# A change to a kernel

A Trainium2 kernel in Tile. Each change is traced through the code before it is run; then its result is given, and at the end why.

## The inputs

From the reference program:

~~~python
D_MODEL = 2048
BATCH = 1
SEQ = 256
DEPTH = 2
N_A_LAYERS = DEPTH // 2
N_B_LAYERS = DEPTH - N_A_LAYERS
SSM_EXPAND = 2
D_INNER = SSM_EXPAND * D_MODEL
SSM_HEAD_DIM = 64
SSM_HEADS = D_INNER // SSM_HEAD_DIM
SSM_GROUPS = 8
SSM_HEADS_PER_GROUP = SSM_HEADS // SSM_GROUPS
SSM_STATE = 128
CONV_K = 4
SSD_CHUNK = 256
CONV_DIM = D_INNER + 2 * SSM_GROUPS * SSM_STATE
A_IN_DIM = D_INNER + CONV_DIM + SSM_HEADS
GNORM_GROUPS = SSM_GROUPS
ATT_HEADS = 16
ATT_HEAD_DIM = D_MODEL // ATT_HEADS
ATT_WIDTH = ATT_HEADS * ATT_HEAD_DIM
B_IN_DIM = 2 * ATT_WIDTH
KV_DIM = 2 * ATT_WIDTH
MOBA_BLOCK = 256
MOBA_TOPK = 3
Q_CHUNK = 32
ROPE_THETA = 10000.0
EPS = 1e-5
kernel_name = "yoco_mamba2_moba_hybrid"
_drawn_inputs = setup_inputs
def setup_inputs(seed: int = 0) -> dict:
    key = jax.random.key(seed)
    ks = jax.random.split(key, 20)
    f32 = jnp.float32
    def nrm(k, shape, scale):
        return jax.random.normal(k, shape, f32) * scale
    def gain(k, shape):
        return 1.0 + 0.01 * jax.random.normal(k, shape, f32)
    dt = jnp.exp(jax.random.uniform(ks[5], (N_A_LAYERS, SSM_HEADS), f32)
                 * (math.log(0.1) - math.log(0.001)) + math.log(0.001))
    dt_bias = dt + jnp.log(-jnp.expm1(-dt))
    return {
        "x": jax.random.normal(ks[0], (BATCH, SEQ, D_MODEL), f32),
        "a_norm_g": gain(ks[1], (N_A_LAYERS, D_MODEL)),
        "a_w_in": nrm(ks[2], (N_A_LAYERS, D_MODEL, A_IN_DIM), D_MODEL ** -0.5),
        "a_conv_w": nrm(ks[3], (N_A_LAYERS, CONV_K, CONV_DIM), CONV_K ** -0.5),
        "a_conv_b": nrm(ks[4], (N_A_LAYERS, CONV_DIM), 0.01),
        "a_dt_bias": dt_bias,
        "a_A_log": jnp.log(jax.random.uniform(ks[6], (N_A_LAYERS, SSM_HEADS), f32, 1.0, 16.0)),
        "a_D": 1.0 + 0.1 * jax.random.normal(ks[7], (N_A_LAYERS, SSM_HEADS), f32),
        "a_gnorm_g": gain(ks[8], (N_A_LAYERS, D_INNER)),
        "a_w_out": nrm(ks[9], (N_A_LAYERS, D_INNER, D_MODEL), D_INNER ** -0.5),
        "kv_norm_g": gain(ks[10], (D_MODEL,)),
        "w_kv": nrm(ks[11], (D_MODEL, KV_DIM), D_MODEL ** -0.5),
        "b_norm_g": gain(ks[12], (N_B_LAYERS, D_MODEL)),
        "b_w_in": nrm(ks[13], (N_B_LAYERS, D_MODEL, B_IN_DIM), D_MODEL ** -0.5),
        "b_w_out": nrm(ks[14], (N_B_LAYERS, ATT_WIDTH, D_MODEL), ATT_WIDTH ** -0.5),
        "final_norm_g": gain(ks[15], (D_MODEL,)),
    }
def setup_inputs(seed=0):
    import zlib
    import numpy as np
    out = dict(_drawn_inputs(seed))
    spreads = {}
    factors = {'a_norm_g': 5.022,
     'a_conv_b': 5.757,
     'a_gnorm_g': 7.993,
     'kv_norm_g': 8.0,
     'b_norm_g': 8.0,
     'final_norm_g': 166.176,
     'a_D': 12.813}
    for name, (base, spread) in spreads.items():
        noise = np.random.default_rng([zlib.crc32(name.encode()), seed]).standard_normal(out[name].shape)
        drawn = base * np.exp(spread * noise) if base else spread * noise
        out[name] = __import__('jax').numpy.asarray(drawn.astype(out[name].dtype))
    for name, factor in factors.items():
        out[name] = (out[name] * factor).astype(out[name].dtype)
    return out
~~~

## The kernel

This version passes the check below. Parts that the changes do not touch are left out, as marked.

~~~python
import math
from contextlib import ExitStack
import concourse.bass as bass
import concourse.tile as tile
from concourse import mybir
from concourse._compat import with_exitstack
from concourse.masks import make_identity
F32 = mybir.dt.float32
F32R = mybir.dt.float32r
I32 = mybir.dt.int32
AF = mybir.ActivationFunctionType
OP = mybir.AluOpType
P = 128
L = 256
D = 2048
DI = 4096
CONV = 6144
NIN = 10304
G = 8
NH = 16
NEG = -1.0e30
EPS = 1e-5
RAW_BUFS = 4
HI_BUFS = 5
LOOK = 3
MAIN_BANKS = 4
LAG = 1500.0
MARGIN = 750.0
MARGIN_PE = 3000.0
ORDER = "B0 d0 C0 x0 z0 x1 z1 z3 x2 B1 z2 x3 o0 o1 C1 x4 o2 z4 x5 z5 o3 x6 z6 o10 x7 o11 o12 o21 z7 o23 o13 o22 o20 p0 p1 p2 p3".split()
LOAD = 4700.0
WRITE = 5000.0
READ = 7000.0
CALM = 7000.0
STREAM = "z7"
LULL = 1500.0
CROSS = 180.0
class Slots:
    def __init__(self, pool, sizes, banks=None):
        self.pool, self.banks, self.held = pool, banks, {}
        self.shape = {t: shape for t, (shape, _) in sizes.items()}
        self.idle = {t: list(range(n)) for t, (_, n) in sizes.items()}
    def free(self, tag):
        return len(self.idle[tag])
    def make(self, tag, i):
        return self.pool.tile(self.shape[tag], F32, name=tag, tag=f"{tag}{i}", bufs=1)
    def take(self, tag):
        assert self.idle[tag], tag
        i = self.idle[tag].pop(0)
        t = self.make(tag, i)
        self.held[t.tensor.name, t.offset] = tag, i
        if self.banks is not None:
            self.banks.add(t.tensor.name)
        return t
    def give(self, key):
        tag, i = self.held.pop(key)
        self.idle[tag].append(i)
class Parts(Slots):
    def __init__(self, pool, tag, place, shape, n):
        super().__init__(pool, {tag: (shape, n)})
        self.place, self.n, self.tile = place, n, None
    def make(self, tag, i):
        if self.tile is None:
            rows, *cols = self.shape[tag]
            self.tile = self.pool.tile([rows, self.n, *cols], F32, name=tag, tag=self.place)
        return self.tile[:, i]
class Clock:
    def __init__(self):
        self.writes, self.reads, self.last, self.banks = {}, {}, 0.0, set()
    def part(self, a):
        if a.tensor.name in self.banks:
            return a.tensor.name, 0, 0
        row = a.ap[0][0]
        first = a.offset % row if row else a.offset
        return a.tensor.name, first, first + sum(step * (n - 1) for step, n in a.ap[1:])
    def after(self, log, part, engine):
        name, lo, hi = part
        return max([end + (engine.latency if by is engine else CROSS) for x, y, end, by in log.get(name, ())
                    if x <= hi and y >= lo], default=0.0)
    def put(self, log, part, end, engine):
        name, lo, hi = part
        log[name] = [e for e in log.get(name, ()) if e[0] < lo or e[1] > hi][-7:] + [(lo, hi, end, engine)]
class Paced:
    def __init__(self, clock, engine, cost, latency):
        self.clock, self.engine, self.cost, self.latency, self.ns = clock, engine, cost, latency, 0.0
    def __getattr__(self, name):
        call = getattr(self.engine, name)
        def run(out, *args, **kw):
            c = self.clock
            ins = [c.part(a) for a in (*args, *kw.values()) if isinstance(a, bass.AP)]
            to = c.part(out)
            start = max([self.ns, c.after(c.writes, to, self), c.after(c.reads, to, self)]
                        + [c.after(c.writes, i, self) for i in ins])
            self.ns = c.last = start + self.cost(name, out, args, kw)
            c.put(c.writes, to, self.ns, self)
            for i in ins:
                c.put(c.reads, i, self.ns, self)
            return call(out, *args, **kw)
        return run
class Side:
    def __init__(self, clock, engines):
        self.gens, self.clock, self.engines = [], clock, engines
    def add(self, gen, ready=None):
        self.gens.append([gen, ready, self.clock.last])
    def advance(self, entry):
        gen, ready, _ = entry
        if ready is not None and not ready():
            return 0
        before = [e.ns for e in self.engines]
        at = 0.0
        try:
            entry[1] = next(gen)
            if isinstance(entry[1], float):
                at, entry[1] = entry[1], None
        except StopIteration:
            self.gens.remove(entry)
        entry[2] = max([entry[2], at] + [e.ns for e, b in zip(self.engines, before) if e.ns > b])
        return 1
    def some(self, most):
        PE = self.engines[0]
        for entry in list(self.gens):
            if most <= 0 or any(e.ns > PE.ns + LAG for e in self.engines):
                return
            if entry[2] <= PE.ns - (MARGIN_PE if getattr(entry[1], "pe", False) else MARGIN):
                most -= self.advance(entry)
    def step(self):
        return sum([self.advance(entry) for entry in list(self.gens)])
@with_exitstack
def trunk_kernel(ctx: ExitStack, tc: tile.TileContext, x, params, heads, a_w_in, a_w_dt, a_w_out, w_kv, b_w_in,
                 b_w_out, final_norm_g, rope_cs, out):
    nc = tc.nc
    clock = Clock()
    def is_ap(v):
        return isinstance(v, bass.AP)
    def pe_cost(name, out, args, kw):
        n = math.prod(out.shape[1:])
        if name == "transpose":
            return n / 1.2
        if kw["rhs"].dtype == F32R:
            return n / 2.4 + 13.5
        return 4 * n / 2.4 * (0.56 if out.shape[0] == 64 else 1.02)
    def act_cost(name, out, args, kw):
        fixed = 50.0 if args[0].tensor.name in clock.banks else 93.0
        return math.prod(out.shape[1:]) / 1.2 + fixed + 94.0 * sum(
            is_ap(kw.get(k)) for k in ("scale", "bias", "accum_out"))
    def dve_cost(name, out, args, kw):
        n = max(math.prod(a.shape[1:]) for a in (out, *filter(is_ap, args)))
        scalars = {"tensor_scalar": args[1:3], "scalar_tensor_tensor": args[1:2]}.get(name, ())
        return n / 0.96 + 69.0 + 60.0 * sum(map(is_ap, scalars))
    PE = Paced(clock, nc.tensor, pe_cost, 0.0)
    ACT = Paced(clock, nc.scalar, act_cost, 143.0)
    DVE = Paced(clock, nc.vector, dve_cost, 127.0)
    POOL, SP = nc.gpsimd, nc.sync
    def dram(t, offset, ap):
        return bass.AP(tensor=t.tensor, offset=t.offset + offset, ap=ap)
    const = ctx.enter_context(tc.tile_pool(name="const", bufs=1))
    big = ctx.enter_context(tc.tile_pool(name="big", bufs=1))
    wts = ctx.enter_context(tc.tile_pool(name="wts", bufs=RAW_BUFS))
    hbm = ctx.enter_context(tc.tile_pool(name="hbm", bufs=1, space=bass.MemoryType.DRAM))
    psum = ctx.enter_context(tc.tile_pool(name="psum", bufs=1, space=bass.MemoryType.PSUM))
    scratch = ExitStack()
    work = scratch.enter_context(tc.tile_pool(name="ssd", bufs=2, reuse_waits="tile"))
    S = [Slots(work, {"T": ([P, 512], 2), "u": ([P, 4, L], 1), "xs": ([P, 4, L], 4), "xd": ([P, 2, 512], 1),
                      "cb": ([P, 384], 4), "em": ([P, 2, 384], 4), "z": ([P, 1024], 1)})]
    banks = Slots(psum, {"s": ([P, 512], 8 - MAIN_BANKS)}, clock.banks)
    spare = Parts(big, "U", "y5", [P, 1024], 2)
    B = {}
    ctx.enter_context(tc.manual_schedule())
    side = Side(clock, [PE, ACT, DVE])
    def of(tag):
        return next(s for s in (banks, S[0], spare) if tag in s.shape)
    def can(*tags):
        def ready():
            return all(of(t).free(t) >= tags.count(t) for t in tags)
        ready.pe = "s" in tags
        return ready
    def take(tag):
        return of(tag).take(tag)
    freed = []
    def give(*tiles):
        for t in tiles:
            key = t.tensor.name, t.offset
            freed.append((next(s for s in (banks, S[0], spare) if key in s.held), key, clock.last))
    def settle(until):
        for f in [f for f in freed if f[2] <= until]:
            f[0].give(f[1])
            freed.remove(f)
    def force(until):
        settle(math.inf)
        hurry[0] = True
        while not until():
            assert side.step(), "side work waits for itself"
            settle(math.inf)
        hurry[0] = False
    def some(most):
        settle(PE.ns - MARGIN)
        side.some(most)
    def copied(t, begin=0.0, issue=700.0):
        copies[0] = max(PE.ns, copies[0], begin) + issue
        clock.put(clock.writes, clock.part(t), copies[0] + READ, POOL)
        return copies[0] + READ
    hurry = [False]
    quiet = [0.0]
    def lull(more=0.0):
        return hurry[0] or PE.ns >= quiet[0] + more
    def begun_now(begin=0.0):
        quiet[0] = max(PE.ns, quiet[0], begin) + LULL
    def make_room(tag):
        force(can(tag))
    blocks = []
    def block(w, n, ks, operand, form, evac, key):
        blocks.append(dict(w=w, n=n, ks=ks, operand=operand, form=form, evac=evac, key=key))
    units = []
    def lay_out():
        for b in blocks:
            ks = b["ks"][::16 if b["form"] == "dt" else 2]
            if b["form"] == "rows":
                units.extend([(b, k, None) for k in ks[:3]] + [(b, k, j) for j in (0, 1) for k in ks[3:]])
            else:
                units.extend((b, k, None) for k in ks)
        def late(first, n, m):
            i = next(i for i, u in enumerate(units) if u[0] is first)
            p, q = units[i:i + n], units[i + n:i + 2 * n]
            units[i:i + 2 * n] = p[:n - m] + q[:n - m] + p[n - m:] + q[n - m:]
        late(blocks[n_out], 4, 2)
        late(blocks[n_fin], 8, 2)
    RAW, HI, LO = {}, {}, {}
    loads, copies, ended = [0.0], [0.0], {}
    def load(u):
        if u >= len(units) or units[u][2] == 1:
            return
        b, k, _ = units[u]
        if b["form"] == "dt":
            t = wts.tile([P, 16, 64], F32, name="raw_dt", tag="raw")
            SP.dma_start(t.rearrange("p k c -> p (k c)"), b["w"])
        else:
            t = wts.tile([P, 2, 512], F32, name="raw", tag="raw")
            if u:
                SP.dma_start(t.rearrange("p i c -> p (i c)"), b["w"][b["n"], k // 2])
            else:
                for i in range(2):
                    SP.dma_start(t[:, i, :], b["w"][b["n"], 0][:, i * 512:(i + 1) * 512])
        RAW[u] = t
        loads[0] = max(loads[0] + 1200.0, DVE.ns)
        clock.put(clock.writes, clock.part(t), loads[0] + LOAD, SP)
    def split(u):
        b, k, j = units[u]
        if j == 1:
            HI[u], LO[u] = HI.pop(("kept", k)), LO.pop(("kept", k))
            return lambda: None
        t = RAW.pop(u)
        if b["form"] == "dt":
            HI[u] = big.tile([P, 16, P], F32R, name="dtp", tag="y6")
            hi, lo = HI[u][:, :, :64], HI[u][:, :, 64:]
        else:
            hi = wts.tile([P, 2, 512], F32R, name="hi", tag="hi", bufs=HI_BUFS)
            lo = wts.tile([P, 2, 512], F32R, name="lo", tag="lo", bufs=HI_BUFS)
            HI[u], LO[u] = hi, lo
        if j == 0:
            HI["kept", k], LO["kept", k] = hi, lo
        ACT.ns = max(ACT.ns, ended.get(u - HI_BUFS, 0.0))
        if not u:
            def part(i):
                ACT.activation(hi[:, i, :], t[:, i, :], AF.Copy)
                DVE.tensor_sub(lo[:, i, :], t[:, i, :], hi[:, i, :].bitcast(F32))
            return part
        ACT.activation(hi, t, AF.Copy)
        return lambda: DVE.tensor_sub(lo, t, hi.bitcast(F32))
    accs = {}
    def bank(name):
        t = psum.tile([P, 512], F32, name=name, tag="mm", bufs=MAIN_BANKS)
        clock.banks.add(t.tensor.name)
        return t
    def products(u):
        b, k, row = units[u]
        acc = accs.setdefault(id(b), {})
        if b["form"] == "dt":
            ps, w = bank("ps_dt"), HI.pop(u)
            for i in range(16):
                PE.matmul(ps, lhsT=w[:, i, :], rhs=b["operand"](i), start=i == 0, stop=i == 15)
            b["evac"](ps)
            some(4)
            return
        hi, lo, k0, k1 = HI.pop(u), LO.pop(u), b["ks"][0], b["ks"][-1]
        last = k + 1 == k1
        rows = (0, 1) if row is None else (row,)
        for j in rows:
            if k == k0:
                acc[j] = bank("ps")
            for i in range(2):
                xo = b["operand"](k + i)
                first, end = k + i == k0, k + i == k1
                xh, xl = xo[:, j * P:(j + 1) * P], xo[:, L + j * P:L + (j + 1) * P]
                PE.matmul(acc[j], lhsT=xh, rhs=hi[:, i, :], start=first, stop=False)
                PE.matmul(acc[j], lhsT=xl, rhs=hi[:, i, :], start=False, stop=False)
                PE.matmul(acc[j], lhsT=xh, rhs=lo[:, i, :], start=False, stop=end)
                if not end:
                    some(2)
            if last:
                b["evac"](acc[j], j)
            if u < 8:
                next(prep, None)
            some(2)
    turned = [0]
    def turn(ps, t, rows=None):
        if rows is not None:
            ACT.activation(ps, ps, AF.Copy, scale=rows[:, t:t + 1])
        if t == 0:
            make_room("U")
            st["U"] = take("U")
            turned[0] += 1
            st["D"] = hbm.tile([L, 512], F32, name="turned", tag=f"D{turned[0] % 2}")
        make_room("T")
        T, U, D = take("T"), st["U"], st["D"]
        DVE.transpose(T.rearrange("p (q j l) -> p q j l", q=4, j=4), ps.rearrange("p (j q l) -> p q j l", q=4, j=4))
        SP.dma_start(D[t * P:(t + 1) * P, :], T)
        written = DVE.ns + WRITE
        freed.append((S[0], (T.tensor.name, T.offset), written))
        if t:
            for q in range(4):
                src = bass.AP(tensor=D.tensor, offset=D.offset + q * P, ap=[[512, 32], [32 * 512, 8], [1, P]])
                POOL.dma_start(U[32 * q:32 * q + 32].rearrange("p (b c) -> p b c", b=8), src)
            begun_now(written)
            return U, copied(U, written, 4 * 600.0)
        return U, None
    def by_channel(U):
        return U.rearrange("p (b j l) -> p j b l", b=8, j=4)
    def in_32s(a):
        return a.rearrange("p j (b l) -> p j b l", l=32)
    g_a = const.tile([P, 16], F32, name="g_a")
    SP.dma_start(g_a, params[:, :16])
    xl = [big.tile([P, D], F32, name=f"xl{t}", tag=f"y{4 + t}") for t in range(2)]
    xv = x[0].rearrange("(t p) d -> p t d", p=P)
    def load_x(h):
        for t in range(2):
            SP.dma_start(xl[t][:, h * 512:(h + 1) * 512], xv[:, t, h * 512:(h + 1) * 512])
    load_x(0)
    ident = const.tile([P, P], F32, name="ident")
    make_identity(nc, ident)
    par = const.tile([P, 336], F32, name="par")
    POOL.dma_start(par, params[:, 16:])
    dta = const.tile([64, 2], F32, name="dta")
    POOL.dma_start(dta, heads)
    tri = const.tile([P, 384], F32, name="tri", tag="c0")
    POOL.memset(tri, 1.0)
    for c in (0, 256):
        POOL.affine_select(out=tri[:, c:c + P], in_=tri[:, c:c + P], compare_op=OP.is_ge, fill=0.0, base=0,
                           pattern=[[1, P]], channel_multiplier=-1)
    def rsqrt(t, count):
        v, h, y, a = (t[:, i, :] for i in range(4))
        DVE.tensor_scalar(v, v, 1.0 / count, EPS, op0=OP.mult, op1=OP.add)
        if DVE.ns > PE.ns:
            yield
        DVE.tensor_scalar(y.bitcast(I32), v.bitcast(I32), 1, None, op0=OP.logical_shift_right)
        DVE.tensor_scalar(h, v, -0.5, None, op0=OP.mult)
# ... lines 356 to 370 left out
    def root(t, count):
        v, h, y, a = (t[:, i, :] for i in range(4))
        DVE.tensor_scalar(v, v, 1.0 / count, EPS, op0=OP.mult, op1=OP.add)
        ACT.activation(h, v, AF.Sqrt)
        DVE.reciprocal(y, h)
        DVE.tensor_mul(a, y, y)
        DVE.tensor_mul(a, a, v)
        DVE.tensor_scalar(a, a, -0.5, 1.5, op0=OP.mult, op1=OP.add)
        DVE.tensor_mul(y, y, a)
    ones = const.tile([P, 2], F32, name="ones")
    DVE.memset(ones[:, 0:1], 1.0)
    ACT.activation(ones[:, 1:2], ones[:, 0:1], AF.Sqrt)
    ss = const.tile([P, 2, 4], F32, name="ss")
    early = big.tile([P, 2, 1024], F32, name="early", tag="y6")
    DVE.memset(early[:, 0, 512:512 + P], 1.0)
    warm = take("s")
    def warm_up():
        w = early[:, 0, 512:512 + P]
        PE.matmul(warm.rearrange("p (a c) -> p a c", a=4), lhsT=w, rhs=w[:, None, :].to_broadcast([P, 4, P]),
                  start=True, stop=True)
    warm_up()
    warm_up()
    nt = const.tile([P, 4, 2], F32, name="r0")
    r0 = nt[:, 2, :]
    r0h = const.tile([P, 2], F32, name="r0h")
    def squares(h):
        ACT.activation(early[:, 0, :512], xl[0][:, h * 512:(h + 1) * 512], AF.Square, accum_out=ss[:, 0, h:h + 1])
        v = xl[1][:, h * 512:(h + 1) * 512]
        DVE.scalar_tensor_tensor(early[:, 1, :512], v, 1.0, v, op0=OP.mult, op1=OP.mult, accum_out=ss[:, 1, h:h + 1])
    def first_norm():
        DVE.tensor_reduce(nt[:, 0, :], ss, axis=mybir.AxisListType.X, op=OP.add)
        root(nt, D)
        DVE.tensor_scalar(r0h, r0, 0.5, None, op0=OP.mult)
    cbias, cw = par[:, 0:48], par[:, 112:304]
    g_gn, g_kv, g_b, Dv = par[:, 48:80], par[:, 80:96], par[:, 96:112], par[:, 304:336]
    negA = const.tile([64, 1], F32, name="negA")
    def parameters():
        DVE.tensor_scalar(cw, cw, 0.5, None, op0=OP.mult)
        DVE.tensor_scalar(cbias, cbias, 0.5, None, op0=OP.mult)
        ACT.activation(negA, dta[:, 1:2], AF.Exp)
        DVE.tensor_scalar(negA, negA, -1.0, None, op0=OP.mult)
    def operand(dst, v, gain):
        ACT.activation(dst[:, :L], v, AF.Copy, scale=gain)
        DVE.scalar_tensor_tensor(dst[:, L:], v, gain, dst[:, :L].bitcast(F32), op0=OP.mult, op1=OP.subtract)
    def operands(dst, v, n=L):
        ACT.activation(dst[:, :, :n], v, AF.Copy)
        DVE.tensor_sub(dst[:, :, n:], v, dst[:, :, :n].bitcast(F32))
    hT = big.tile([P, 16, 2 * L], F32R, name="hT", tag="op")
    yn = {}
    st = {}
    when = {}
    def h_gen():
        for k in range(16):
            p = take("s")[:, :L]
            for t in range(2):
                PE.transpose(p[:, t * P:(t + 1) * P], xl[t][:, k * P:(k + 1) * P], ident)
            operand(hT[:, k, :], p, g_a[:, k:k + 1])
            st["h", k] = True
            banks.give((p.tensor.name, p.offset))
            yield
    def dt_evac(ps):
        w = big.tile([P, 5, L], F32, name="dtw", tag="y7")
        v, t, t2 = (w[0:64, i, :] for i in range(3))
        ACT.activation(t, ps[0:64, L:], AF.Copy)
        DVE.tensor_copy(t2, ps[64:128, :L])
        DVE.tensor_add(v, ps[0:64, :L], t)
        DVE.tensor_add(v, v, t2)
        make_room("s")
        p = take("s")[:, :L]
        for i in range(2):
            PE.transpose(p[:, i * P:(i + 1) * P], r0[:, i:i + 1].to_broadcast([P, P]), ident)
        DVE.tensor_mul(v, v, p[0:64])
        give(p)
        DVE.tensor_scalar(v, v, dta[:, 0:1], None, op0=OP.add)
        side.add(dt_gen(w))
    def dt_gen(w):
# ... lines 447 to 451 left out
        DVE.tensor_scalar(m, e, 2.0, None, op0=OP.add)
# ... lines 453 to 461 left out
        DVE.scalar_tensor_tensor(m, m, 1.0, s, op0=OP.add, op1=OP.mult)
        DVE.tensor_scalar(e, u, 0.0, None, op0=OP.max)
        dt = s2
        DVE.scalar_tensor_tensor(dt, m, 2.0, e, op0=OP.mult, op1=OP.add)
        yield
        a, b = m, e
        DVE.tensor_scalar(b, dt, negA, None, op0=OP.mult)
        POOL.memset(u, 1.0)
        yield
        DVE.tensor_tensor_scan(a, u, b, 0.0, OP.mult, OP.add)
        yield
        AC = hbm.tile([64, L], F32, name="AC")
        POOL.dma_start(AC, a)
        st["AC"] = AC
        b = w[:, 2, :]
        DVE.tensor_copy(b[64:128, :], a)
        DVE.tensor_copy(b[0:64, :], dt)
        yield DVE.ns + 3000.0
        yield can("s")
        p = take("s")[:, :L].rearrange("p (t c) -> p t c", t=2)
        for t in range(2):
            PE.transpose(p[:, t, :], b[:, t * P:(t + 1) * P], ident)
        yield
        dal = const.tile([P, 2, P], F32, name="dal", tag="c1")
# ... lines 486 to 488 left out
    def conv_gen(U, there, c, key, group=None):
# ... lines 490 to 507 left out
        DVE.scalar_tensor_tensor(v, u, 1.0, v, op0=OP.add, op1=OP.mult)
        st[key], when[key] = v, clock.last
        if group is None:
            give(u)
            return
        yield
        U = u.rearrange("p j l -> p (j l)")
# ... lines 515 to 517 left out
        X = hbm.tile([P, 1024], F32, name="turned_x", tag=f"X{group % 2}")
        SP.dma_start(X, U)
        written = DVE.ns + WRITE
        for b in range(4):
            src = bass.AP(tensor=X.tensor, offset=X.offset + b * L, ap=[[1024, 32], [32 * 1024, 4], [1, L]])
            POOL.dma_start(U[32 * b:32 * b + 32].rearrange("p (a c) -> p a c", a=4), src)
        yield copied(U, written, 4 * 600.0)
        yield lambda: "dal" in st and can("xd")()
        xd = take("xd")
        for t in range(2):
# ... lines 528 to 531 left out
        give(u)
        st["xd", group], when["xd", group] = xd, clock.last
    def conv_evac(c, key, group=None):
        def evac(ps, t):
            U, there = turn(ps, t, r0)
            if t:
                side.add(conv_gen(U, there, c, key, group))
        return evac
    def cb_gen(q):
        B, C = st.pop(("B", q)), st.pop(("C", q))
# ... lines 542 to 552 left out
    def c_evac(q):
        base = conv_evac(40 + 4 * q, ("C", q))
        def evac(ps, t):
            base(ps, t)
            if t:
                side.add(cb_gen(q), lambda: ("B", q) in st and ("C", q) in st)
        return evac
    def em_gen(g, j):
        c = 4 * g + j
        E = take("em")
        AC = st["AC"]
        R = bass.AP(tensor=AC.tensor, offset=AC.offset + 2 * c * L, ap=[[0, P], [L, 2], [1, L]])
        POOL.dma_start(E[:, :, :L], R)
        begun_now()
        yield copied(E)
# ... lines 568 to 575 left out
        DVE.tensor_mul(E, E, st["cb", g][:, None, :].to_broadcast([P, 2, 384]))
        st["em", g, j], when["em", g, j] = E, clock.last
        st["ems", g] = st.get(("ems", g), 0) + 1
        if st["ems", g] == 4:
            give(st["cb", g])
    def y_gen(g):
# ... lines 582 to 585 left out
        Q = []
        for i in (0, 2):
            q = take("s").rearrange("p (j l) -> p j l", j=2)
            Q.append(q)
            for j in (i, i + 1):
                E = st.pop(("em", g, j))
# ... lines 592 to 616 left out
    def norm_gen(g):
# ... lines 618 to 622 left out
        s = big.tile([P, 4, L], F32, name="squares", tag=f"y{g % 5}")
# ... lines 624 to 632 left out
        v = const.tile([P, 4, 2], F32, name=f"nt{g % 2}")
# ... lines 634 to 639 left out
        R = take("s")[:, :L]
# ... lines 641 to 647 left out
        yn[g] = big.tile([P, 4, 2 * L], F32R, name=f"yn{g}", tag=f"y{g % 5}")
# ... lines 649 to 653 left out
    def z_gen(U, there, g):
        yield there
        if g in (1, 3):
            yield lambda: g == 1 or st.get(("n", 1)) == 4
            z = big.tile([P, 1024], F32, name=f"z{g}", tag="y4")
# ... lines 659 to 663 left out
        DVE.scalar_tensor_tensor(z, z, 1.0, U, op0=OP.add, op1=OP.mult)
        give(U)
        st["z", g] = z
    def z_evac(g):
        def evac(ps, t):
            U, there = turn(ps, t, r0h)
            if t:
                side.add(z_gen(U, there, g))
        return evac
    def x_evac(g):
        base = conv_evac(4 * g, ("xs", g), g)
        def evac(ps, t):
            base(ps, t)
            if not t:
                return
            for j in range(4):
                side.add(em_gen(g, j), lambda: "AC" in st and can("em")() and lull())
            side.add(y_gen(g))
            side.add(norm_gen(g), lambda: st.get(("n", g)) == 4)
        return evac
    def h_op(k):
        return hT[:, k, :]
    def open_b():
        force(lambda: not side.gens)
        scratch.close()
        p = scratch.enter_context(tc.tile_pool(name="att", bufs=2, reuse_waits="tile"))
# ... lines 690 to 692 left out
        B["x1T"] = [p.tile([P, 8, L], F32, name=f"x1T{i}", tag=f"V{i}", bufs=1) for i in range(2)]
        cs = p.tile([P, 2, L], F32, name="cs", bufs=1)
        POOL.dma_start(cs, rope_cs)
        B["cs"] = cs
        negm = const.tile([P, L], F32, name="negm", tag="c1")
        POOL.memset(negm, 0.0)
        POOL.affine_select(out=negm[:, P:], in_=negm[:, P:], compare_op=OP.is_ge, fill=NEG, base=0,
                           pattern=[[-1, P]], channel_multiplier=1)
        B["negm"] = negm
    def x1_load(t):
        for n in range(4):
            yield lambda: lull(LULL) and ("o", n) in st and can("T")()
            x1, w, c = B["x1"][t], take("T"), slice(n * 512, (n + 1) * 512)
            POOL.dma_start(w, xv[:, t, c])
            begun_now()
            yield copied(w)
            DVE.tensor_add(x1[:, c], x1[:, c], w)
            give(w)
            st["x1", t] = n
# ... lines 712 to 731 left out
    def out_evac(n, first, last):
        def evac(ps, t):
            if "x1" not in B:
                B["x1"] = [big.tile([P, D], F32, name=f"x1{i}", tag=f"y{7 - i}") for i in range(2)]
# ... lines 736 to 746 left out
            if n == 0:
                B["kvop"] = big.tile([P, 16, 2 * L], F32R, name="kvop", tag="op")
            side.add(x1_gen(n))
            if n == 3:
                side.add(r1_gen())
                B["K"] = [big.tile([P, 8, L], F32, name=f"K{i}", tag=f"y{4 + i}") for i in range(2)]
        return evac
    def r1_gen():
        yield lambda: all(("squares", n, t) in st for n in range(4) for t in range(2))
        p = B["p"]
        r1 = p.tile([P, 4, 2], F32, name="r1", bufs=1)
# ... lines 758 to 761 left out
        r1h = p.tile([P, 2], F32, name="r1h", bufs=1)
        DVE.tensor_scalar(r1h, r1, 0.5, None, op0=OP.mult)
        B["r1h"] = r1h
        yield can("s")
        R = take("s")[:, :L]
# ... lines 767 to 769 left out
        rB = const.tile([P, L], F32, name="rB", tag="c0")
# ... lines 771 to 773 left out
        csr = p.tile([P, 2, L], F32, name="csr", bufs=1)
        DVE.tensor_mul(csr, B["cs"], rB[:, None, :].to_broadcast([P, 2, L]))
        B["csr"] = csr
        bop = [big.tile([P, 4, 2 * L], F32R, name=f"bop{i}", tag=f"y{i}") for i in range(4)]
# ... lines 778 to 786 left out
        B["V"] = [p.tile([P, 2, 1024], F32, name=f"V{i}", tag=f"V{i}", bufs=1) for i in range(2)]
# ... lines 788 to 795 left out
        elif kind in "BCxz":
# ... lines 797 to 805 left out
    def rope(dst, u, cs):
        tmp = take("T")
        t, dst = in_32s(tmp.rearrange("p (h l) -> p h l", h=2)), in_32s(dst)
        cos, sin = (in_32s(cs[:, i:i + 1, :]).to_broadcast([P, 2, 8, 32]) for i in range(2))
        DVE.tensor_mul(t[0:64], u[64:128], sin[64:128])
        DVE.tensor_mul(t[64:128], u[0:64], sin[0:64])
        DVE.tensor_mul(dst, u, cos)
        DVE.tensor_add(dst, dst, t)
        give(tmp)
    class Half:
        def __init__(self, U, i, left):
            self.U, self.heads, self.left = U, by_channel(U)[:, 2 * i:2 * i + 2], left
        def read(self):
            self.left[0] -= 1
            if not self.left[0]:
                give(self.U)
    def two(U):
        left = [2]
        return [Half(U, i, left) for i in range(2)]
    def k_evac(n):
        def gen(half, there, h):
            yield there
            yield can("T")
            rope(B["K"][h // 8][:, h % 8:h % 8 + 2, :], half.heads, B["csr"])
            half.read()
            st["k", h] = True
        def evac(ps, t):
            U, there = turn(ps, t)
            if t:
                for i, half in enumerate(two(U)):
                    side.add(gen(half, there, 4 * n + 2 * i), lambda: "csr" in B)
        return evac
    def v_evac(n):
        def evac(ps, t):
            if "V" not in B:
                force(lambda: "V" in B)
            ACT.activation(B["V"][n // 2][:, t, n % 2 * 512:(n % 2 + 1) * 512], ps, AF.Copy,
                           scale=B["r1h"][:, t:t + 1])
            if n == 3 and t:
                B["oop"] = big.tile([P, 16, 2 * L], F32R, name="oop", tag="op")
        return evac
    scale = float(P) ** -0.5
    def att_gen(half, there, h0):
# ... lines 849 to 873 left out
        for e in range(2):
            for i, c in enumerate((slice(0, 128), slice(128, 384))):
                a = 2 * e + i
                ACT.activation(E[:, e, c], E[:, e, c], AF.Exp, bias=m[:, 4 + a:5 + a], scale=scale,
                               accum_out=m[:, 8 + a:9 + a])
        yield
        DVE.reciprocal(m[:, 12:16], m[:, 8:12])
# ... lines 881 to 885 left out
        W = take("PT")
        DVE.transpose(W.rearrange("p e l -> p (e l)").rearrange("p (b k l) -> p k b l", b=4, k=6),
                      E.rearrange("p e (k b l) -> p (e k) b l", k=3, b=4))
        X = hbm.tile([P, 768], F32, name="turned_E", tag=f"E{h0 // 2 % 2}")
        SP.dma_start(X, W.rearrange("p e l -> p (e l)"))
        written = DVE.ns + WRITE
        freed.append((S[0], (W.tensor.name, W.offset), written))
        for b in range(4):
            src = bass.AP(tensor=X.tensor, offset=X.offset + b * 192, ap=[[768, 32], [32 * 768, 4], [1, 192]])
            POOL.dma_start(E[32 * b:32 * b + 32].rearrange("p e l -> p (e l)").rearrange("p (a c) -> p a c", a=4), src)
        yield copied(E, written, 4 * 600.0)
        Wk = E.rearrange("p e l -> p (e l)").rearrange("p (a e k l) -> p e k a l", a=4, e=2, k=3)
# ... lines 898 to 906 left out
        yield
        if ("gate", h0) not in st:
            yield can("q")
            z = take("q")
# ... lines 911 to 914 left out
        gate = st.pop(("gate", h0))
        DVE.tensor_mul(gate.heads, in_32s(o), gate.heads)
        give(o)
        yield
        operands(in_32s(B["oop"][:, h0:h0 + 2, :]), gate.heads, 8)
        gate.read()
        st["op", h0] = st["op", h0 + 1] = True
    def q_evac(n):
        def evac(ps, t):
            U, there = turn(ps, t)
            if t:
                for i, half in enumerate(two(U)):
                    side.add(att_gen(half, there, 4 * n + 2 * i))
        return evac
    def gate_gen(U, there, n):
        yield there
        for c in (slice(0, 512), slice(512, 1024)):
            yield can("T")
            th = take("T")
            ACT.activation(th, U[:, c], AF.Tanh, scale=0.5)
            yield
            DVE.scalar_tensor_tensor(U[:, c], th, 1.0, U[:, c], op0=OP.add, op1=OP.mult)
            give(th)
        for i, half in enumerate(two(U)):
            st["gate", 4 * n + 2 * i] = half
    def zb_evac(n):
        def evac(ps, t):
            U, there = turn(ps, t)
            if t:
                side.add(gate_gen(U, there, n))
        return evac
    def b_op(k):
        return B["bop"][k // 4][:, k % 4, :]
    for n in range(4):
        block(w_kv, n, range(16), lambda k: B["kvop"][:, k, :], "x", k_evac(n), "kv")
    for n in range(4):
        block(w_kv, 4 + n, range(16), lambda k: B["kvop"][:, k, :], "x", v_evac(n), "kv")
    for kind, n in ("z0", "q0", "q1", "q2", "z1", "q3", "z2", "z3"):
        n = int(n)
        if kind == "q":
            block(b_w_in, n, range(16), b_op, "x", q_evac(n), "b")
        else:
            block(b_w_in, 4 + n, range(16), b_op, "x", zb_evac(n), "b")
    def fin_add(n, t, ps):
        v = B["x1"][t][:, n * 512:(n + 1) * 512]
        DVE.tensor_add(v, ps, v)
        make_room("T")
        s = take("T")
        ACT.activation(s, v, AF.Square, accum_out=ss[:, t, n:n + 1])
        give(s)
        return v
    def fin_evac(n):
        def evac(ps, t):
            if n == 1 and t == 0:
                ACT.activation(ones[:, 1:2], ones[:, 0:1], AF.Sqrt)
            if n == 0 and t == 0:
                B["gf"] = big.tile([P, D], F32, name="gf", tag="y0")
                POOL.dma_start(B["gf"], dram(final_norm_g, 0, [[0, P], [1, D]]))
            v = fin_add(n, t, ps)
            DVE.tensor_mul(v, v, B["gf"][:, n * 512:(n + 1) * 512])
        return evac
    def fin_part():
        p = B["p"].tile([P, 2], F32, name="part", bufs=1)
        DVE.tensor_reduce(p, ss[:, :, 0:3], axis=mybir.AxisListType.X, op=OP.add)
        DVE.tensor_scalar(p, p, 1.0 / D, EPS, op0=OP.mult, op1=OP.add)
        B["part"] = p
    def last_evac(ps, t):
# ... lines 982 to 988 left out
        sq, w = take("T"), B["p"].tile([P, 7], F32, name="sfin", bufs=2)
        s, s2, b, m, h, y, a = (w[:, i:i + 1] for i in range(7))
        ACT.activation(sq[:, :256], v, AF.Square, accum_out=s)
        DVE.scalar_tensor_tensor(sq[:, 256:], v2, 1.0, v2, op0=OP.mult, op1=OP.mult, accum_out=s2)
        give(sq)
        DVE.scalar_tensor_tensor(b, s2, 1.0 / D, B["part"][:, t:t + 1], op0=OP.mult, op1=OP.add)
# ... lines 995 to 998 left out
        DVE.scalar_tensor_tensor(a, y, h, y, op0=OP.mult, op1=OP.mult)
        DVE.scalar_tensor_tensor(y, a, 1.5, y, op0=OP.add, op1=OP.mult)
        for engine, c, e in ((DVE, 0, 256), (ACT, 256, 1024), (DVE, 1024, 1536), (None, 1536, 2048)):
            if engine is ACT:
                ACT.activation(o[:, c:e], o[:, c:e], AF.Copy, scale=y)
            elif engine is DVE:
                DVE.tensor_scalar(o[:, c:e], o[:, c:e], y, None, op0=OP.mult)
            else:
                DVE.scalar_tensor_tensor(o[:, c:e], o[:, c:e], y, gf[:, c:e], op0=OP.mult, op1=OP.mult)
            SP.dma_start(dram(out, t * P * D + c, [[D, P], [1, e - c]]), o[:, c:e])
    n_fin = len(blocks)
    for n in range(4):
        block(b_w_out, n, range(16), lambda k: B["oop"][:, k, :], "rows" if n == 3 else "x",
              last_evac if n == 3 else fin_evac(n), "op")
    names = {id(blocks[i]): name for i, name in names.items()}
    lay_out()
    first_p = next(i for i, u in enumerate(units) if u[0] is blocks[n_out])
    prep = h_gen()
    for h in range(1, 3):
        load(2 * h - 2)
        load(2 * h - 1)
        load_x(h)
    part = split(0)
    for i in range(2):
        next(prep)
        if not i:
            warm_up()
        part(i)
    next(prep)
    banks.give((warm.tensor.name, warm.offset))
    load(4)
    begun = 1
    for u in range(len(units)):
        while begun <= min(u + (1 if u < 7 else u - 5 if u < 7 + LOOK else LOOK), len(units) - 1):
            split(begun)()
            load(begun + RAW_BUFS)
            if begun == 1:
                load_x(3)
            begun += 1
        if u in (1, 3, 5, 6):
            squares(u // 2)
        if u == 7:
            first_norm()
        if u == 7:
            parameters()
        b, k, _ = units[u]
        need = b["key"], k + (15 if b["form"] == "dt" else 1)
        if need not in st:
            force(lambda: need in st)
        if u == first_p + 4:
            open_b()
        products(u)
        ended[u] = PE.ns
        if k + 2 > b["ks"][-1]:
            st["done", names.get(id(b))] = True
    scratch.close()
_OUTS = [((1, 256, 2048), 'float32')]
def _rope_table():
    import numpy as _np
    f = _np.float32
    inv = f(10000.0) ** (-_np.arange(0, 128, 2, dtype=f) / f(128))
    ang = _np.arange(256, dtype=f)[:, None] * inv[None, :]
    cos, sin = _np.cos(ang).T, _np.sin(ang).T
    return _np.ascontiguousarray(_np.stack([_np.concatenate([cos, cos]), _np.concatenate([sin, -sin])], axis=1),
                                 dtype=f)
def _laid_out(inputs):
    import numpy as _np
    def tiles(w):
        k, n = w.shape
        return w.reshape(k // 256, 2, 128, n // 512, 512).transpose(3, 0, 2, 1, 4).reshape(n // 512, k // 256, 128, 1024)
    def channels(v):
        return v.reshape(-1, 128).T
    i = {n: _np.asarray(a) for n, a in inputs.items()}
    w = i["a_w_in"][0]
    first = w.shape[1] - 64
    dt = w[:, first:].reshape(16, 128, 64).transpose(1, 0, 2).reshape(128, 1024)
    conv = _np.concatenate([channels(i["a_conv_w"][0][t]) for t in range(4)], axis=1)
    d = _np.repeat(i["a_D"][0].reshape(32, 2), 64, axis=1).T
    params = _np.concatenate([channels(i["a_norm_g"]), channels(i["a_conv_b"]), channels(i["a_gnorm_g"]),
                              channels(i["kv_norm_g"]), channels(i["b_norm_g"]), conv, d], axis=1)
    heads = _np.stack([i["a_dt_bias"][0], i["a_A_log"][0]], axis=1)
    return [("x", i["x"]), ("params", params), ("heads", heads), ("a_w_in", tiles(w[:, :first])), ("a_w_dt", dt),
            ("a_w_out", tiles(i["a_w_out"][0])), ("w_kv", tiles(i["w_kv"])), ("b_w_in", tiles(i["b_w_in"][0])),
            ("b_w_out", tiles(i["b_w_out"][0])), ("final_norm_g", i["final_norm_g"]), ("rope_cs", _rope_table())]
def kernel(**inputs):
    import numpy as _np
    import concourse.bacc as _bacc
    import concourse.tile as _tile
    from concourse import mybir as _mybir
    from concourse.bass_utils import run_bass_kernel_spmd as _run
    nc = _bacc.Bacc("TRN2", target_bir_lowering=False, num_devices=1)
    arrays, args = {}, []
    named = [(n, _np.ascontiguousarray(a)) for n, a in _laid_out(inputs)]
    for name, a in named:
        arrays[f"in_{name}_dram"] = a
        args.append(nc.dram_tensor(f"in_{name}_dram", a.shape, _mybir.dt.from_np(a.dtype), kind="ExternalInput").ap())
    for i, (shape, dtype) in enumerate(_OUTS):
        dt = _mybir.dt.from_np(_np.dtype(dtype))
        args.append(nc.dram_tensor(f"out_{i}_dram", shape, dt, kind="ExternalOutput").ap())
    with _tile.TileContext(nc) as tc:
        trunk_kernel(tc, *args)
    r = _run(nc, [arrays], core_ids=[0])
    got = tuple(r.results[0][f"out_{i}_dram"] for i in range(len(_OUTS)))
    return got[0]
~~~

## The check

Each version is built for the chip and then run in the instruction-level simulator with its race detector on. The run must end, and the outputs must be finite and agree with the reference within bounds. A version can fail by a data race, a semaphore race, a deadlock, NaN or inf, wrong values, a read of memory that it has not written, or a refusal by the build. The simulator fills memory that was never written with NaN and refuses most reads of bytes that still belong to an earlier tile. Tile gives a tile its slot at its first write; tiles of one tag take their slots in the order in which the code first writes them, while other ready work may be reordered; a deadlock over slots is found when the kernel is built.

## Change 1, to the kernel above

~~~diff
--- before.py
+++ after.py
@@ -126,7 +126,7 @@
     def step(self):
         return sum([self.advance(entry) for entry in list(self.gens)])
 @with_exitstack
-def trunk_kernel(ctx: ExitStack, tc: tile.TileContext, x, params, heads, a_w_in, a_w_dt, a_w_out, w_kv, b_w_in,
+def trunk_kernel(ctx: ExitStack, tc: tile.TileContext, x, xT, params, heads, a_w_in, a_w_dt, a_w_out, w_kv, b_w_in,
                  b_w_out, final_norm_g, rope_cs, out):
     nc = tc.nc
     clock = Clock()
@@ -226,7 +226,7 @@
         late(blocks[n_fin], 8, 2)
     RAW, HI, LO = {}, {}, {}
     loads, copies, ended = [0.0], [0.0], {}
-    def load(u):
+    def load(u, half=None):
         if u >= len(units) or units[u][2] == 1:
             return
         b, k, _ = units[u]
@@ -234,12 +234,11 @@
             t = wts.tile([P, 16, 64], F32, name="raw_dt", tag="raw")
             SP.dma_start(t.rearrange("p k c -> p (k c)"), b["w"])
         else:
-            t = wts.tile([P, 2, 512], F32, name="raw", tag="raw")
-            if u:
+            t = RAW[0] if half else wts.tile([P, 2, 512], F32, name="raw", tag="raw")
+            if half is None:
                 SP.dma_start(t.rearrange("p i c -> p (i c)"), b["w"][b["n"], k // 2])
             else:
-                for i in range(2):
-                    SP.dma_start(t[:, i, :], b["w"][b["n"], 0][:, i * 512:(i + 1) * 512])
+                SP.dma_start(t[:, half, :], b["w"][b["n"], 0][:, half * 512:(half + 1) * 512])
         RAW[u] = t
         loads[0] = max(loads[0] + 1200.0, DVE.ns)
         clock.put(clock.writes, clock.part(t), loads[0] + LOAD, SP)
@@ -266,7 +265,7 @@
             return part
         ACT.activation(hi, t, AF.Copy)
         return lambda: DVE.tensor_sub(lo, t, hi.bitcast(F32))
-    accs = {}
+    accs, held = {}, []
     def bank(name):
         t = psum.tile([P, 512], F32, name=name, tag="mm", bufs=MAIN_BANKS)
         clock.banks.add(t.tensor.name)
@@ -296,7 +295,9 @@
                 PE.matmul(acc[j], lhsT=xh, rhs=lo[:, i, :], start=False, stop=end)
                 if not end:
                     some(2)
-            if last:
+            if last and u == 7:
+                held.append((acc[j], j))
+            elif last:
                 b["evac"](acc[j], j)
             if u < 8:
                 next(prep, None)
@@ -328,19 +329,16 @@
     def in_32s(a):
         return a.rearrange("p j (b l) -> p j b l", l=32)
     g_a = const.tile([P, 16], F32, name="g_a")
-    SP.dma_start(g_a, params[:, :16])
-    xl = [big.tile([P, D], F32, name=f"xl{t}", tag=f"y{4 + t}") for t in range(2)]
+    nc.scalar.dma_start(g_a, params[:, :16])
+    xt = [big.tile([P, 8, L], F32, name=f"xt{t}", tag=f"y{4 + t}") for t in range(2)]
     xv = x[0].rearrange("(t p) d -> p t d", p=P)
-    def load_x(h):
-        for t in range(2):
-            SP.dma_start(xl[t][:, h * 512:(h + 1) * 512], xv[:, t, h * 512:(h + 1) * 512])
-    load_x(0)
+    def load_x(k, n):
+        SP.dma_start(xt[k // 8][:, k % 8:k % 8 + n, :], xT[:, k:k + n, :])
+    load_x(0, 1)
     ident = const.tile([P, P], F32, name="ident")
     make_identity(nc, ident)
     par = const.tile([P, 336], F32, name="par")
-    POOL.dma_start(par, params[:, 16:])
     dta = const.tile([64, 2], F32, name="dta")
-    POOL.dma_start(dta, heads)
     tri = const.tile([P, 384], F32, name="tri", tag="c0")
     POOL.memset(tri, 1.0)
     for c in (0, 256):
@@ -381,7 +379,7 @@
     DVE.memset(ones[:, 0:1], 1.0)
     ACT.activation(ones[:, 1:2], ones[:, 0:1], AF.Sqrt)
     ss = const.tile([P, 2, 4], F32, name="ss")
-    early = big.tile([P, 2, 1024], F32, name="early", tag="y6")
+    early = big.tile([P, 2, 1024], F32, name="early", tag="y0")
     DVE.memset(early[:, 0, 512:512 + P], 1.0)
     warm = take("s")
     def warm_up():
@@ -394,11 +392,19 @@
     r0 = nt[:, 2, :]
     r0h = const.tile([P, 2], F32, name="r0h")
     def squares(h):
-        ACT.activation(early[:, 0, :512], xl[0][:, h * 512:(h + 1) * 512], AF.Square, accum_out=ss[:, 0, h:h + 1])
-        v = xl[1][:, h * 512:(h + 1) * 512]
-        DVE.scalar_tensor_tensor(early[:, 1, :512], v, 1.0, v, op0=OP.mult, op1=OP.mult, accum_out=ss[:, 1, h:h + 1])
+        total, s = early[:, 0, :512], early[:, 1, h % 2 * 512:(h % 2 + 1) * 512]
+        v = xt[h // 4][:, h % 4 * 2:h % 4 * 2 + 2, :].rearrange("p k l -> p (k l)")
+        ACT.activation(s if h else total, v, AF.Square)
+        if h:
+            DVE.tensor_add(total, total, s)
     def first_norm():
-        DVE.tensor_reduce(nt[:, 0, :], ss, axis=mybir.AxisListType.X, op=OP.add)
+        p = take("s")
+        for t in range(2):
+            for i in range(2):
+                PE.matmul(p[:, t:t + 1], lhsT=early[:, 0, i * L + t * P:i * L + (t + 1) * P], rhs=ones[:, 0:1],
+                          start=i == 0, stop=i == 1)
+        DVE.tensor_copy(nt[:, 0, :], p[:, 0:2])
+        give(p)
         root(nt, D)
         DVE.tensor_scalar(r0h, r0, 0.5, None, op0=OP.mult)
     cbias, cw = par[:, 0:48], par[:, 112:304]
@@ -421,12 +427,8 @@
     when = {}
     def h_gen():
         for k in range(16):
-            p = take("s")[:, :L]
-            for t in range(2):
-                PE.transpose(p[:, t * P:(t + 1) * P], xl[t][:, k * P:(k + 1) * P], ident)
-            operand(hT[:, k, :], p, g_a[:, k:k + 1])
+            operand(hT[:, k, :], xt[k // 8][:, k % 8, :], g_a[:, k:k + 1])
             st["h", k] = True
-            banks.give((p.tensor.name, p.offset))
             yield
     def dt_evac(ps):
         w = big.tile([P, 5, L], F32, name="dtw", tag="y7")
@@ -1014,31 +1016,35 @@
     lay_out()
     first_p = next(i for i, u in enumerate(units) if u[0] is blocks[n_out])
     prep = h_gen()
-    for h in range(1, 3):
-        load(2 * h - 2)
-        load(2 * h - 1)
-        load_x(h)
+    load(0, 0)
+    load_x(1, 1)
+    load(0, 1)
+    for h in range(1, 4):
+        load_x(2 * h, 2)
+        load(h)
     part = split(0)
     for i in range(2):
         next(prep)
-        if not i:
-            warm_up()
         part(i)
-    next(prep)
     banks.give((warm.tensor.name, warm.offset))
+    load_x(8, 2)
     load(4)
+    POOL.dma_start(par, params[:, 16:])
+    POOL.dma_start(dta, heads)
     begun = 1
     for u in range(len(units)):
         while begun <= min(u + (1 if u < 7 else u - 5 if u < 7 + LOOK else LOOK), len(units) - 1):
             split(begun)()
             load(begun + RAW_BUFS)
-            if begun == 1:
-                load_x(3)
+            if begun < 4:
+                load_x(8 + 2 * begun, 2)
             begun += 1
-        if u in (1, 3, 5, 6):
-            squares(u // 2)
-        if u == 7:
+        if 1 <= u <= 8:
+            squares(u - 1)
+        if u == 8:
             first_norm()
+            for ps, j in held:
+                blocks[0]["evac"](ps, j)
         if u == 7:
             parameters()
         b, k, _ = units[u]
@@ -1077,7 +1083,8 @@
     params = _np.concatenate([channels(i["a_norm_g"]), channels(i["a_conv_b"]), channels(i["a_gnorm_g"]),
                               channels(i["kv_norm_g"]), channels(i["b_norm_g"]), conv, d], axis=1)
     heads = _np.stack([i["a_dt_bias"][0], i["a_A_log"][0]], axis=1)
-    return [("x", i["x"]), ("params", params), ("heads", heads), ("a_w_in", tiles(w[:, :first])), ("a_w_dt", dt),
+    xt = i["x"][0].T.reshape(16, 128, 256).transpose(1, 0, 2)
+    return [("x", i["x"]), ("xT", xt), ("params", params), ("heads", heads), ("a_w_in", tiles(w[:, :first])), ("a_w_dt", dt),
             ("a_w_out", tiles(i["a_w_out"][0])), ("w_kv", tiles(i["w_kv"])), ("b_w_in", tiles(i["b_w_in"][0])),
             ("b_w_out", tiles(i["b_w_out"][0])), ("final_norm_g", i["final_norm_g"]), ("rope_cs", _rope_table())]
 def kernel(**inputs):
~~~

### Trace

1. The diff in order.
- `trunk_kernel` gains `xT`.
- `load` gains `half`, touching tag "raw" and `RAW[0]`.
- `held` keeps unit 7's two "mm" accumulators.
- `g_a` is loaded from the ACT queue.
- `xl` becomes `xt`, two [P, 8, 256] tiles on tags y4 and y5; `load_x(k, n)` loads columns of `xT`.
- The `par` and `dta` DMAs move later.
- `early` moves from tag y6 to y0.
- `squares` sums elementwise over `k`; `first_norm` reduces over partitions with four matmuls into an "s" bank.
- `h_gen` loses its transposes.
- The prologue and main loop are reordered; `_laid_out` adds `xT`.

2. Host layout. `i["x"][0].T` is [2048, 256]; `reshape(16, 128, 256).transpose(1, 0, 2)` gives [128, 16, 256], so `xT[p, k, l]` is channel 128k+p of token l. The old transposes produced the same layout per `k`. The list order "x", "xT", "params" matches the signature. This closes.

3. `load` with `half`. `load(0, 0)`: 0 is falsy, so a new tile is made; `half is None` is false, so `t[:, 0, :]` is written from columns 0:512. `load(0, 1)`: `RAW[0]` exists, and `t[:, 1, :]` takes 512:1024. Both precede `split(0)`, which pops `RAW[0]`. Later calls pass None and write whole tiles. Units 0 to 3 fill the four raw slots; `load(4)` is emitted after both `part(i)` calls, which hold the last reads of slot 0. This closes.

4. Is every `xt` column written before its first read? Writes are k=0, then 1, then 2-3, 4-5 and 6-7 in the prologue, 8-9 after `split(0)`, and `load_x(8 + 2 * begun, 2)` for begun 1, 2, 3: 10-11 at u=0, 12-13 at u=1, 14-15 at u=2. The prologue takes two steps of `prep`, k=0 and 1. Each `products(u)` takes two more, k=2u+2 and 2u+3: u=0 reads 2 and 3, u=3 reads 8 and 9, u=6 reads 14 and 15. Every read follows its write.

5. Does dropping the third `next(prep)` starve a need? `prep` is not in `side`, so a missing key would trip `assert side.step()`. At u=0 the need is ("h", 1), set in the prologue; at u=3 it is ("h", 7), set by `products(2)`; at u=7 it is ("h", 15), set by `products(6)`. The dt unit at u=8 needs ("h", 15) too. All are met.

6. Can the SP queue lock up, with `load_x(14, 2)` behind `load(7)`? `load(7)` needs raw slot 3 free, hence `split(3)`, emitted just before at u=2. That split needs raw data already loaded and hi/lo slots, of which four of five are then used. ACT meets its first read of k=14 at u=6, far behind. There is no cycle. `g_a` on the ACT queue precedes its reader and waits for nothing; the Trainium skill says a DMA issued from ACT is served by hardware descriptor generation, so the queue is legal.

7. `squares`. It runs at u=1 to 8 with h=0 to 7. `v = xt[h // 4][:, h % 4 * 2:h % 4 * 2 + 2, :]` covers k=2h and 2h+1: h=0 gives 0,1; h=4 gives 8,9; h=7 gives 14,15. All were loaded by u=2. For h=0, `total` is written by ACT; afterwards ACT writes `s`, alternating columns 0:512 and 512:1024 of row 1, and DVE adds. `total` is columns 0:512 of row 0, disjoint from the ones at 512:640 used by `warm_up`. The first read of `total` is at h=1, after its write.

8. `first_norm`. `total[:, i*256 + l]` holds partial sums for token l; the lhsT slice `i * L + t * P` over 128 columns selects tokens 128t onward, ending at most at 512. Against `ones[:, 0:1]`, which the memset filled, the product is [128, 1], one sum per token, with both `i` added. This equals the old row sum over 2048 channels. Operands are fp32 SBUF and the output is fp32 PSUM, which is legal.

9. Does t=1's `start` in the same bank spoil t=0's column? By the Trainium skill's PSUM page, `first_mm` clears status bits over the bank and quadrants, not data, and the hazard is for a group still open. Column 0's group has finished with its second matmul, and nothing adds to it later. The `DVE.tensor_copy` reads columns 0:2, both written. Matmuls into the bank and the copy depend through one tile, so Tile adds the wait.

10. Is an "s" slot free at `take("s")` on u=8? There are four; `warm` was given back, `h_gen` no longer takes any, and side generators that take an "s" slot arise only from evacuations, which are held. Four are free. `give(p)` finds its key since `p` is the full tile.

11. The held evacuations. Block 0 with 16 ks stepped by 2 spans u=0 to 7, and at u=7 `last` is 14+1 == 15, so both rows are held. At u=8 they run after `first_norm`, in order 0, 1, with `blocks[0]["evac"]`, the block registered from "B0". The registration lines are partly left out; nevertheless the old `first_norm` at u=7 agrees with a block ending there. Two of four "mm" banks stay occupied; `products(8)` takes its bank only afterwards. `dt_evac` then reads `r0`, already written.

12. Tag reuse. y5: `U` gets its first write from the held turn at u=8, after `squares(7)`, the last read of `xt[1]`. y4's printed later users (z1, z3, the norm tiles for g=4, K0) come much later. y6: `split(8)` writes `dtp` at u=7, since the bound there is 7+2=9; `early` is still live then, but now sits in y0. y0's next printed user is `norm_gen(0)`, added by an x0 evacuation, well after `first_norm`. `early` is 8 KiB per partition, as `yn0` is, so y0 does not grow.

13. Moved and removed writes. `par` and `dta` are now DMAed in the prologue; `parameters()` at u=7 is the first printed read, and slicing `par` in Python reads nothing. `ss` is no longer filled by `squares`; `fin_part` reads columns 0:3 after `fin_add` wrote them. `r1_gen`'s reads and `x1_gen`'s writes are left out, but its guard on ("squares", n, t) precedes the reads. No printed line still uses `xl` as the old tile list; `products` binds its own.

14. Engine cycle at u=8: PE waits on DVE's last add, emitted earlier; DVE's copy waits on PE. The splits emitted first, units 10 and 11, reuse hi slots freed by `products(4)` and `products(5)`. PE has those behind it. No loop forms.

15. Weighing: no fault was found. The riskiest new access is the late `early` and `xt[1]` read at u=8; it is closed by `early` moving to "y0" and by the held evacuation following `squares(u - 1)`. The forecast is a pass, with residual doubt from left-out lines.

Verdict before the run: it passes the check (chance of passing: 88 in 100).

### Result

The version passed the check.

## Why change 1 passed

A near version deadlocked:

~~~text
DeadlockException: Deadlock detected!
Tile dtp_301 (needed by I-302, InstActivation from kernel.py::98) is waiting for a slot of tag 'y6' of pool 'big' (bufs=1); all of that tag's slots are held by early_94.
Tile raw_304 (needed by I-305, InstDMACopy from kernel.py::239) is waiting for a slot of tag 'raw' (without tag= or offset=, a tile's tag is its name) of pool 'wts' (bufs=4); all of that tag's slots are held by raw_233, raw_257, raw_281, raw_dt_209.
If the tiles on a line above must be live at the same time, raise bufs= for their tag or give some of them another tag.
  line 1105, in kernel: with _tile.TileContext(nc) as tc:
~~~

From that version to this one:

~~~diff
--- before.py
+++ after.py
@@ -380,5 +380,5 @@
     ACT.activation(ones[:, 1:2], ones[:, 0:1], AF.Sqrt)
     ss = const.tile([P, 2, 4], F32, name="ss")
-    early = big.tile([P, 2, 1024], F32, name="early", tag="y6")
+    early = big.tile([P, 2, 1024], F32, name="early", tag="y0")
     DVE.memset(early[:, 0, 512:512 + P], 1.0)
     warm = take("s")
~~~

The weak point is the lifetime of `early`. Before change 1, `squares` last ran at u=6, so "y6" was free when `split(8)` wrote `dtp` at u=7. Change 1 runs `squares` at u=1 to 8 and lets `first_norm` read `total` at u=8. Yet the bound at u=7, 7+2=9, still emits `split(8)` before `squares(6)`. The line that keeps this sound is `tag="y0"` on `early`: its next printed user, `norm_gen(0)`, follows an x0 evacuation, well after u=8.

The near version differs only there. With `tag="y6"`, `dtp_301` waits for the slot held by `early_94`. Its I-302, an InstActivation, is likely the hi copy of unit 8. Under `tc.manual_schedule()`, the ACT writes of `squares(6)` and `squares(7)` stand behind it, so `early` cannot be released: a cycle found at build.

The second line of the message is a consequence. `raw_304` is likely `load(12)`; the raw slots are held by `raw_dt_209`, whose first reader is that activation, and likely by units 9 to 11. The deciding rule, that a tag's slot passes on only after the old tile's last access, comes from the message and the code.

On a chip. No chip run of this version is shown, and a pass in the simulator leaves that open.

The trace in hindsight. The forecast was right. Step 12 decided it: `dtp` is written at u=7 while "`early` is still live then, but now sits in y0"; the near run confirms that conflict. The recounts agree: bound 9 at u=7, 8 KiB for `early`, k=14 and 15 read in `products(6)`, units 10 and 11 reusing the hi slots of units 4 and 5. Step 11 rested partly on left-out registration lines for block 0, and step 13 on the left-out lines of `r1_gen` and `x1_gen`. The pass settles both doubts for the simulator: block 0 ends at u=7, and `ss` is filled before it is read.

To carry over. When a change moves later the last access of a tile in a one-slot tag, find the next tile of that tag and check that its first write is emitted after that access; if, under `tc.manual_schedule()`, the same in-order engine meets the write first, the build deadlocks.
